# A change to a kernel

A Trainium2 kernel in Tile for eight cores. Each change is traced through the code before it is run; then its result is given, and at the end why.

## The inputs

From the reference program:

~~~python
D_MODEL = 1024
BATCH = 1
SEQ = 1024
DEPTH = 1
EXPAND = 2
D_MIX = EXPAND * D_MODEL
HEAD_DIM = 64
D_SSD = D_MIX // 2
D_SB = D_MIX - D_SSD
N_SSD_HEADS = D_SSD // HEAD_DIM
N_SB_HEADS = D_SB // HEAD_DIM
SSD_GROUPS = 2
SSD_STATE = 128
CONV_WIDTH = 4
D_CONV = D_SSD + 2 * SSD_GROUPS * SSD_STATE
SSD_CHUNK = 128
SB_BLOCK = 128
D_FF = -(-8 * D_MODEL // (3 * 256)) * 256
N_MOD = 6
EPS = 1e-6
IN_SPLITS = [int(s) for s in np.cumsum([D_SSD, D_CONV, N_SSD_HEADS, D_SB, D_SB])]
D_IN_PROJ = IN_SPLITS[-1] + D_SB
kernel_name = "hymba_ssd_stickbreaking_adaln_block"
_drawn_inputs = setup_float32
def setup_float32(seed: int = 0) -> dict:
    key = jax.random.key(0)
    ks = jax.random.split(key, 24)
    f32 = jnp.float32
    nrm = lambda k, shape, s: jax.random.normal(k, shape, f32) * s
    dt0 = jnp.exp(jax.random.uniform(ks[8], (DEPTH, N_SSD_HEADS), f32,
                                     float(np.log(1e-3)), float(np.log(1e-1))))
    dt_bias = dt0 + jnp.log(-jnp.expm1(-dt0))
    return {
        "x": nrm(ks[0], (BATCH, SEQ, D_MODEL), 1.0),
        "c": nrm(ks[1], (BATCH, D_MODEL), 1.0),
        "w_ada": nrm(ks[2], (DEPTH, D_MODEL, N_MOD * D_MODEL), 0.5 * D_MODEL ** -0.5),
        "b_ada": nrm(ks[3], (DEPTH, N_MOD * D_MODEL), 0.01),
        "norm1_w": 1.0 + nrm(ks[4], (DEPTH, D_MODEL), 0.02),
        "w_in": nrm(ks[5], (DEPTH, D_MODEL, D_IN_PROJ), D_MODEL ** -0.5),
        "conv_w": nrm(ks[6], (DEPTH, CONV_WIDTH, D_CONV), CONV_WIDTH ** -0.5),
        "conv_b": nrm(ks[7], (DEPTH, D_CONV), 0.01),
        "dt_bias": dt_bias,
        "a_log": jnp.log(jax.random.uniform(ks[9], (DEPTH, N_SSD_HEADS), f32, 1.0, 16.0)),
        "d_skip": 1.0 + nrm(ks[10], (DEPTH, N_SSD_HEADS), 0.02),
        "ssd_norm_w": 1.0 + nrm(ks[11], (DEPTH, D_SSD), 0.02),
        "q_norm_w": 1.0 + nrm(ks[12], (DEPTH, HEAD_DIM), 0.02),
        "k_norm_w": 1.0 + nrm(ks[13], (DEPTH, HEAD_DIM), 0.02),
        "w_out": nrm(ks[14], (DEPTH, D_MIX, D_MODEL), D_MIX ** -0.5),
        "norm2_w": 1.0 + nrm(ks[15], (DEPTH, D_MODEL), 0.02),
        "w_gate": nrm(ks[16], (DEPTH, D_MODEL, D_FF), D_MODEL ** -0.5),
        "w_up": nrm(ks[17], (DEPTH, D_MODEL, D_FF), D_MODEL ** -0.5),
        "w_down": nrm(ks[18], (DEPTH, D_FF, D_MODEL), D_FF ** -0.5),
    }
def setup_float32(seed=0):
    import zlib
    import numpy as np
    out = dict(_drawn_inputs(seed))
    spreads = {}
    factors = {'b_ada': 4.602,
     'norm1_w': 8.0,
     'conv_b': 47.218,
     'd_skip': 64.0,
     'ssd_norm_w': 24.376,
     'q_norm_w': 8.0,
     'k_norm_w': 8.0,
     'norm2_w': 8.0}
    for name, (base, spread) in spreads.items():
        noise = np.random.default_rng([zlib.crc32(name.encode()), seed]).standard_normal(out[name].shape)
        drawn = base * np.exp(spread * noise) if base else spread * noise
        out[name] = __import__('jax').numpy.asarray(drawn.astype(out[name].dtype))
    for name, factor in factors.items():
        out[name] = (out[name] * factor).astype(out[name].dtype)
    return out
def setup_inputs():
    return {k: jnp.asarray(v).astype(jnp.bfloat16) for k, v in setup_float32(0).items()}
~~~

## The kernel

This version passes the check below.

~~~python
from concourse import mybir
import concourse.bass as bass
import contextlib
F = mybir.dt.float32
B = mybir.dt.bfloat16
A = mybir.ActivationFunctionType
O = mybir.AluOpType
AX = mybir.AxisListType
RG = [list(range(8))]
MESH = ("core_a", "core_b", "hbm")
EPS = 1e-6
def input_shard_spec():
    return {
        "c": (None, MESH),
        "w_ada": (None, MESH, None),
        "dt_bias": (None, MESH),
        "a_log": (None, MESH),
        "d_skip": (None, MESH),
    }
def rev(ap):
    (ps, pn), (s, n) = ap.ap
    return bass.AP(ap.tensor, ap.offset + s * (n - 1), [[ps, pn], [-s, n]])
def kernel(tc, ins, outs):
    nc = tc.nc
    out = outs[0]
    sy, ac, ve, gp, pe = nc.sync, nc.scalar, nc.vector, nc.gpsimd, nc.tensor
    x = ins["x"][0]
    w_in = ins["w_in"][0]
    w_ada = ins["w_ada"][0]
    hs = lambda half: slice(half * 512, (half + 1) * 512)
    NOSYNC = mybir.DependencyInfo(mybir.DependencyClass.NoSync, mybir.DependencyReason.DATA)
    SYNC = mybir.DependencyInfo(mybir.DependencyClass.Sync, mybir.DependencyReason.DATA)
    SETOF = {A.Sigmoid: "sig", A.Softplus: "sp", A.Exp: "exp", A.Silu: "silu"}
    def preload(func):
        act(tiny[:], cs[:], func)
    phase = {"set": None, "cur": [], "prev": []}
    def act(dst, src, func, **kw):
        i = ac.activation(dst, src, func, **kw)
        s = SETOF[func]
        if s != phase["set"]:
            phase["set"], phase["prev"], phase["cur"] = s, phase["cur"], []
        for nm in phase["prev"]:
            tc.add_manual_dep(i.ins, nm, NOSYNC, reason="table order")
        phase["cur"].append(i.ins.name)
        return i
    stream = []
    def chunk(dst, src, depth=3):
        i = sy.dma_start(out=dst, in_=src)
        if len(stream) >= depth:
            tc.add_manual_dep(i.ins, stream[-depth], SYNC, reason="paced weight stream")
        stream.append(i.ins.name)
    es = contextlib.ExitStack()
    cst = es.enter_context(tc.sbuf_pool(name="cst", bufs=1))
    xpp = es.enter_context(tc.sbuf_pool(name="xpp", bufs=1, side="right"))
    frcm = tc.sbuf_pool(name="front", bufs=1, side="right")
    frp = frcm.__enter__()
    early = tc.sbuf_pool(name="early", bufs=1, side="right")
    ea = early.__enter__()
    ident = cst.tile([128, 128], B, name="ident")
    gp.memset(ident[:], 0.0)
    gp.affine_select(out=ident[:], in_=ident[:], pattern=[[1, 128]], compare_op=O.not_equal, fill=1.0,
                     base=0, channel_multiplier=-1)
    mhalf = cst.tile([128, 16], F, name="mhalf")
    gp.memset(mhalf[:], -0.5)
    warm = cst.tile([128, 512], B, name="warm")
    ve.memset(warm[:], 0.0)
    alog = cst.tile([128, 2], B, name="alog")
    cw = cst.tile([128, 1], B, name="c_col")
    sy.dma_start(out=cw[:], in_=ins["c"][0].rearrange("(p o) -> p o", o=1))
    xp = [xpp.tile([128, 2, 1024], B, name=f"xp{i}", tag="xp", bufs=4) for i in range(4)]
    xt = [xp[i // 2][:, i % 2, :] for i in range(8)]
    def xload(i):
        return sy.dma_start(out=xp[i][:], in_=x[i * 256:(i + 1) * 256, :].rearrange("(n p) d -> p n d", p=128))
    sy.dma_start(out=alog[:], in_=ins["a_log"][0].partition_broadcast(128))
    xload(0)
    wa1 = ea.tile([128, 2048], B, name="wa1")
    sy.dma_start(out=wa1[:], in_=w_ada[:, 0:2048])
    for i in range(1, 3):
        xload(i)
    pid = nc.sync.partition_id()
    g = pid // 4
    wt = {}
    cols = {"k": 3600 + pid * 128, "q": 2576 + pid * 128, "v": 4624 + pid * 128,
            "x": 1024 + pid * 128, "B": 2048 + g * 128, "C": 2304 + g * 128, "z": pid * 128}
    def wcols(c0, n=128):
        return w_in[:, bass.ds(c0, n)].rearrange("(k p) d -> p k d", p=128)
    def wload(n):
        wt[n] = ea.tile([128, 8, 128], B, name="w_" + n)
        return sy.dma_start(out=wt[n][:], in_=wcols(cols[n]))
    rows = ea.tile([128, 128], B, name="rows")
    ve.memset(rows[:], 0.0)
    rows2 = ea.tile([128, 128], B, name="rows2")
    ve.memset(rows2[:], 0.0)
    r128 = lambda v: v.rearrange("(r p) -> r p", p=128)
    sy.dma_start(out=rows[0:48, :], in_=r128(ins["b_ada"][0]))
    sy.dma_start(out=rows[48:56, :], in_=r128(ins["norm1_w"][0]))
    dtb = cst.tile([128, 2], B, name="dtb")
    dsk = cst.tile([128, 1], B, name="dsk")
    ones = cst.tile([128, 128], B, name="ones")
    ve.memset(ones[:], 1.0)
    U = cst.tile([128, 128], B, name="U")
    gp.affine_select(out=U[:], in_=ones[:], pattern=[[1, 128]], compare_op=O.is_ge, fill=0.0,
                     base=0, channel_multiplier=-1)
    mneg = cst.tile([128, 128], B, name="mneg")
    gp.memset(mneg[:], 0.0)
    gp.affine_select(out=mneg[:], in_=mneg[:], pattern=[[1, 128]], compare_op=O.is_ge, fill=-1e30,
                     base=0, channel_multiplier=-1)
    hb = cst.tile([128, 2], B, name="hb")
    ve.memset(hb[:], 0.0)
    ve.memset(hb[0:64, 0:1], 1.0)
    ve.memset(hb[64:128, 1:2], 1.0)
    ps = es.enter_context(tc.psum_pool(name="ps", bufs=1))
    cnt = [0]
    def pt(tag, shape=(128, 512), dt=F, bufs=1):
        cnt[0] += 1
        return ps.tile(list(shape), dt, tag=tag, name=f"{tag}_{cnt[0]}", bufs=bufs)
    mmt = lambda: pt("mm", bufs=2)
    lgt = lambda dt=F: pt("lg", (128, 1024), dt, bufs=2)
    tpt = lambda: pt("tp", (128, 1024), B)
    avt = lambda: pt("av")
    wp = mmt()
    for i in range(15):
        pe.matmul(wp[:], lhsT=warm[:, 0:128], rhs=warm[:], start=True, stop=True)
    cs = cst.tile([128, 1], F, name="cs")
    tiny = cst.tile([128, 1], F, name="tiny")
    act(cs[:], cw[:], A.Exp, scale=-1.0)
    ve.tensor_scalar(out=cs[:], in0=cs[:], scalar1=1.0, scalar2=None, op0=O.add)
    ve.reciprocal(cs[:], cs[:])
    aa = cst.tile([128, 2], F, name="aa")
    act(aa[:], alog[:], A.Exp)
    csf = cst.tile([128, 1], F, name="csf")
    ve.tensor_tensor(out=csf[:], in0=cs[:], in1=cw[:], op=O.mult)
    csil = cst.tile([128, 2], B, name="csil")
    ve.tensor_copy(csil[:, 0:1], csf[:])
    ve.tensor_tensor(out=csil[:, 1:2], in0=csf[:], in1=csil[:, 0:1], op=O.subtract)
    def mods(wa, n, nm):
        mp = avt()
        for j in range(n):
            pe.matmul(mp[:, 2 * j:2 * j + 2], lhsT=wa[j // 8][:, (j % 8) * 128:(j % 8 + 1) * 128], rhs=csil[:], start=True, stop=True)
        mine = cst.tile([128, n], F, name="mine" + nm)
        last = ve.tensor_reduce(out=mine[:], in_=mp[:, 0:2 * n].rearrange("p (j t) -> p j t", t=2), axis=AX.X, op=O.add)
        every = cst.tile([128, 8, n], F, name="every" + nm)
        with tc.collective(replica_groups=RG, shared_outs=[every[:]], sems=1) as cc:
            (recv,) = cc.sems
            inc = cc.remote_dma_broadcast_einops(every[:], mine[:], remote_sem=recv, repeat="R p f -> S p R f")
            cc.wait_inc(recv, inc, acquire=[every[:]])
        return last, every
    def modsum(every, n, nm):
        md = cst.tile([128, n], F, name="md" + nm)
        ve.tensor_reduce(out=md[:], in_=every[:].rearrange("p r j -> p j r"), axis=AX.X, op=O.add)
        return md
    ss = cst.tile([128, 8], F, name="ss")
    rs = cst.tile([128, 8], F, name="rs")
    rsh = cst.tile([128, 8], B, name="rsh")
    dg = ea.tile([128, 8, 128], B, name="dg")
    junk = ea.tile([128, 2, 1024], B, name="junk")
    def invsqrt(dst, src, n, scale, eps=EPS):
        ve.tensor_scalar(out=dst, in0=src, scalar1=scale, scalar2=eps, op0=O.mult, op1=O.add)
        gp.tensor_tensor(out=dst, in0=dst, in1=mhalf[:, 0:n], op=O.pow)
    def xnorm(i0, both=False):
        ac.activation(junk[:, 1, :], xt[i0], A.Square, accum_out=ss[:, i0:i0 + 1])
        if both:
            ac.activation(junk[:, 0, :], xt[i0 + 1], A.Square, accum_out=ss[:, i0 + 1:i0 + 2])
        else:
            ve.scalar_tensor_tensor(out=junk[:, 0, :], in0=xt[i0 + 1], scalar=1.0, in1=xt[i0 + 1], op0=O.mult,
                                    op1=O.mult, accum_out=ss[:, i0 + 1:i0 + 2])
        sl = slice(i0, i0 + 2)
        invsqrt(rs[:, sl], ss[:, sl], 2, 1.0 / 1024)
        if not both:
            diagrs(i0)
    def diagrs(i0):
        for i in (i0, i0 + 1):
            ve.tensor_scalar(out=dg[:, i, :], in0=ident[:], scalar1=rs[:, i:i + 1], scalar2=None, op0=O.mult)
    hT = ea.tile([128, 8, 1024], B, name="hT")
    def xtrans(half, dst):
        for j in range(4):
            i = half * 4 + j
            for k in dst:
                pe.matmul(dst[k][:, j * 128:(j + 1) * 128], lhsT=xt[i][:, k * 128:(k + 1) * 128], rhs=dg[:, i, :],
                          start=True, stop=True)
    def xtk(half, dst):
        for k in dst:
            for j in range(4):
                i = half * 4 + j
                pe.matmul(dst[k][:, j * 128:(j + 1) * 128], lhsT=xt[i][:, k * 128:(k + 1) * 128], rhs=dg[:, i, :],
                          start=True, stop=True)
    def evac(half, dst):
        for k in dst:
            if k in (2, 3, 5, 7):
                ve.tensor_scalar(out=hT[:, k, hs(half)], in0=dst[k], scalar1=a1[:, k:k + 1], scalar2=sh1[:, k:k + 1],
                                 op0=O.mult, op1=O.add)
            else:
                ac.activation(hT[:, k, hs(half)], dst[k], A.Identity, scale=a1[:, k:k + 1], bias=sh1[:, k:k + 1])
    def six():
        l0, l1 = lgt(), lgt()
        t0, v0 = pt("tp"), avt()
        return {0: l0[:, 0:512], 1: l0[:, 512:1024], 2: l1[:, 0:512], 3: l1[:, 512:1024], 4: t0[:], 5: v0[:]}
    xnorm(0)
    last, every1 = mods([wa1[:, 0:1024], wa1[:, 1024:2048]], 16, "1")
    i = xload(3)
    tc.add_manual_dep(i.ins, last.ins.name, SYNC, reason="exchange first")
    rp = tpt()
    pe.transpose(rp[:, 0:128], rows[:], ident[:])
    col1 = cst.tile([128, 56], F, name="col1")
    ve.tensor_copy(col1[:], rp[:, 0:56])
    wt["dt"] = ea.tile([128, 8, 2], B, name="w_dt")
    i = sy.dma_start(out=wt["dt"][:], in_=wcols(2560 + pid * 2, 2))
    tc.add_manual_dep(i.ins, last.ins.name, SYNC, reason="exchange first")
    for n in ("k", "q"):
        i = wload(n)
        tc.add_manual_dep(i.ins, last.ins.name, SYNC, reason="exchange first")
    sy.dma_start(out=dtb[:], in_=ins["dt_bias"][0].partition_broadcast(128))
    xnorm(2)
    d0 = six()
    d0[6], d0[7] = mmt()[:], mmt()[:]
    xtrans(0, d0)
    for i in range(4):
        xtk(0, {k: d0[k] for k in (7, 6, 5)})
    xnorm(4)
    xnorm(6, True)
    ET = mybir.EngineType
    fixed = tc.manual_schedule(engines={ET.PE, ET.Activation, ET.DVE})
    fixed.__enter__()
    md1 = modsum(every1, 16, "1")
    sh1 = cst.tile([128, 8], F, name="sh1")
    a1 = cst.tile([128, 8], F, name="a1")
    ve.tensor_tensor(out=sh1[:], in0=md1[:, 0:8], in1=col1[:, 0:8], op=O.add)
    ve.tensor_tensor(out=a1[:], in0=md1[:, 8:16], in1=col1[:, 8:16], op=O.add)
    ve.scalar_tensor_tensor(out=a1[:], in0=a1[:], scalar=1.0, in1=col1[:, 48:56], op0=O.add, op1=O.mult)
    evac(0, {k: d0[k] for k in range(4)})
    diagrs(6)
    evac(0, {k: d0[k] for k in range(4, 8)})
    sy.dma_start(out=rows2[56:64, :], in_=r128(ins["norm2_w"][0]))
    sy.dma_start(out=rows2[64:72, :], in_=r128(ins["ssd_norm_w"][0]))
    for h in range(2):
        sy.dma_start(out=rows2[72:73, h * 64:(h + 1) * 64], in_=ins["q_norm_w"][0:1, :])
        sy.dma_start(out=rows2[73:74, h * 64:(h + 1) * 64], in_=ins["k_norm_w"][0:1, :])
    for n in ("v", "x"):
        wload(n)
    ccol = [pid * 128, 1024 + g * 128, 1280 + g * 128]
    for j in range(3):
        sy.dma_start(out=rows2[75 + 4 * j:79 + 4 * j, :], in_=ins["conv_w"][0][:, bass.ds(ccol[j], 128)])
        sy.dma_start(out=rows2[87 + j:88 + j, :], in_=ins["conv_b"][0:1, bass.ds(ccol[j], 128)])
    for h in range(2):
        sy.dma_start(out=dsk[h * 64:(h + 1) * 64, :], in_=ins["d_skip"][0][h:h + 1].partition_broadcast(64))
    for n in ("B", "C", "z"):
        wload(n)
    wa2 = []
    for i in range(2):
        t = xpp.tile([128, 2, 1024], B, name=f"wa2_{i}", tag="xp", bufs=4)
        sy.dma_start(out=t[:].rearrange("p a b -> p (a b)"), in_=w_ada[:, 2048 + i * 2048:4096 + i * 2048])
        wa2 += [t[:, 0, :], t[:, 1, :]]
    xown = cst.tile([128, 1024], B, name="xown")
    sy.dma_start(out=xown[:], in_=x[bass.ds(pid * 128, 128), :])
    wo = [cst.tile([128, 4, 1024], B, name=f"wo{i}", tag="wo", bufs=4) for i in range(4)]
    for i in range(4):
        chunk(wo[i][:], ins["w_out"][0].rearrange("(k p) d -> p k d", p=128)[:, 4 * i:4 * i + 4, :], 2)
    mixcm = tc.sbuf_pool(name="mixp", bufs=1)
    mix = mixcm.__enter__()
    smask = mix.tile([128, 1024], B, name="smask")
    gp.memset(smask[:], 0.0)
    gp.affine_select(out=smask[:, 896:1024], in_=smask[:, 896:1024], pattern=[[-1, 128]],
                     compare_op=O.is_gt, fill=1.0, base=0, channel_multiplier=1)
    Ts = [frp.tile([128, 1025], F, name=f"T{i}") for i in range(3)]
    for t in Ts:
        gp.memset(t[:, 1024:1025], 1.0)
    def proj(n, half):
        p = mmt()
        for k in range(8):
            pe.matmul(p[:], lhsT=wt[n][:, k, :], rhs=hT[:, k, hs(half)], start=(k == 0), stop=(k == 7))
        return p
    ce2 = lambda t: t[:].rearrange("p (c e) -> p c e", e=2)
    bc3 = lambda t: t[:].unsqueeze(1).to_broadcast([128, 8, 2])
    dtr = cst.tile([128, 16], F, name="dtr")
    dtv = cst.tile([128, 16], F, name="dtv")
    adt = cst.tile([128, 16], F, name="adt")
    ah = cst.tile([128, 2, 16], B, name="ah")
    ahn = cst.tile([128, 2, 16], B, name="ahn")
    def timestep(dtp, t):
        if True:
            for k in range(8):
                pe.matmul(dtp[:, 2 * t:2 * t + 2], lhsT=hT[:, k, t * 128:(t + 1) * 128], rhs=wt["dt"][:, k, :],
                          start=(k == 0), stop=(k == 7))
        if t < 7:
            return
        ve.tensor_tensor(out=ce2(dtr), in0=dtp[:, 0:16].rearrange("p (c e) -> p c e", e=2), in1=bc3(dtb), op=O.add)
        act(dtv[:], dtr[:], A.Softplus)
    def adecay():
        ve.scalar_tensor_tensor(out=ce2(adt), in0=ce2(dtv), scalar=-1.0, in1=bc3(aa), op0=O.mult, op1=O.mult)
        ve.tensor_copy(ah[:, 0, :], adt[:])
        ve.tensor_tensor(out=ah[:, 1, :], in0=adt[:], in1=ah[:, 0, :], op=O.subtract)
        ve.tensor_scalar(out=ahn[:], in0=ah[:], scalar1=-1.0, scalar2=None, op0=O.mult)
    col = cst.tile([128, 128], F, name="col")
    qkw = cst.tile([128, 1], F, name="qkw")
    def columns():
        rp = tpt()
        pe.transpose(rp[:, 0:128], rows2[:], ident[:])
        ve.tensor_copy(col[:], rp[:, 0:128])
        ve.tensor_tensor(out=qkw[:], in0=col[:, 72:73], in1=col[:, 73:74], op=O.mult)
    khat = mix.tile([128, 1024], B, name="khat")
    qraw = mix.tile([128, 1024], B, name="qraw")
    kraw = mix.tile([128, 1024], B, name="kraw", tag="kraw")
    nrq = cst.tile([128, 16], F, name="nrq")
    sqs, rr = {}, {}
    def raw(nm, dst, half, eng=None, mid=None):
        p = mmt()
        for k in range(8):
            if mid:
                mid(k)
            pe.matmul(p[:], lhsT=wt[nm][:, k, :], rhs=hT[:, k, hs(half)], start=(k == 0), stop=(k == 7))
        return lambda: rawcopy(nm, dst, half, eng, p)
    def rawcopy(nm, dst, half, eng, p):
        if eng is ac:
            ac.copy(dst[:, hs(half)], p[:])
        else:
            ve.tensor_copy(dst[:, hs(half)], p[:])
        sq = mix.tile([128, 512], B, name="sq", tag="sq", bufs=2)
        if half:
            ac.activation(sq[:], p[:], A.Square)
        else:
            ve.tensor_tensor(out=sq[:], in0=dst[:, hs(half)], in1=dst[:, hs(half)], op=O.mult)
        sqs[nm, half] = sq
    def sums(nm, half):
        p = avt()
        sq = sqs[nm, half]
        for t in range(4):
            pe.matmul(p[:, 2 * t:2 * t + 2], lhsT=sq[:, t * 128:(t + 1) * 128], rhs=hb[:], start=True, stop=True)
        r = cst.tile([128, 8], F, name=f"r{nm}{half}")
        invsqrt(r[:], p[:, 0:8], 8, 1.0 / 64)
        rr[nm, half] = r
    khl = {}
    def ksplit(half):
        r = rr["k", half]
        rhl = khl[half] = cst.tile([128, 2, 8], B, name=f"rkhl{half}")
        ve.tensor_copy(rhl[:, 0, :], r[:])
        ve.tensor_tensor(out=rhl[:, 1, :], in0=r[:], in1=rhl[:, 0, :], op=O.subtract)
    def kscale(half):
        rhl = khl[half]
        p = pt("tp")
        for t in range(4):
            for u in range(2):
                for h in range(2):
                    pe.matmul(p[64 * h:64 * h + 64, t * 128:(t + 1) * 128],
                              lhsT=rhl[:, u, 2 * t + h:2 * t + h + 1].to_broadcast([128, 64]), rhs=ident[:],
                              start=(u == 0), stop=(u == 1))
        ve.scalar_tensor_tensor(out=khat[:, hs(half)], in0=kraw[:, hs(half)], scalar=qkw[:], in1=p[:],
                                op0=O.mult, op1=O.mult)
    def qscale(half):
        ve.tensor_scalar(out=nrq[:, 8 * half:8 * half + 8], in0=rr["q", half][:], scalar1=-0.125, scalar2=None,
                         op0=O.mult)
    nacs = cst.tile([128, 16], F, name="nacs")
    dst_ = cst.tile([128, 16], F, name="dst_")
    dec = cst.tile([128, 16], F, name="dec")
    def cums():
        acp = avt()
        for j, lt in enumerate((U, ones)):
            for t in range(2):
                pe.matmul(acp[:, 16 * j:16 * j + 16], lhsT=lt[:], rhs=ah[:, t, :], start=(t == 0), stop=(t == 1))
        ve.tensor_scalar(out=nacs[:], in0=acp[:, 0:16], scalar1=-1.0, scalar2=None, op0=O.mult)
        ve.tensor_tensor(out=dst_[:], in0=acp[:, 16:32], in1=nacs[:], op=O.add)
        ve.tensor_copy(dec[:], acp[:, 16:32])
    def cexps():
        act(dec[:], dec[:], A.Exp)
        act(dst_[:], dst_[:], A.Exp)
    E1 = mix.tile([128, 16, 128], B, name="E1")
    Ld = mix.tile([128, 16, 128], B, name="Ld")
    dps = {}
    def decays(pair):
        p = lgt()
        for q in range(2):
            q4 = 2 * pair + q
            for j in range(4):
                ce = q4 * 4 + j
                for t in range(2):
                    pe.matmul(p[:, q * 512 + j * 128:q * 512 + (j + 1) * 128],
                              lhsT=ah[:, t, ce:ce + 1].to_broadcast([128, 128]), rhs=U[:],
                              start=(j == 0 and t == 0), stop=(t == 1), skip_group_check=True)
        c8 = slice(pair * 8, pair * 8 + 8)
        act(E1[:, c8, :], p[:].rearrange("p (j l) -> p j l", j=8), A.Exp)
        dps[pair] = p
    def masked(pair):
        p = dps[pair]
        for q in range(2):
            q4 = 2 * pair + q
            o = p[:, q * 512:(q + 1) * 512]
            for t in range(2):
                pe.matmul(o, lhsT=U[:], rhs=ahn[:, t, q4 * 4:q4 * 4 + 4].unsqueeze(2).to_broadcast([128, 4, 128]),
                          start=False, stop=True, skip_group_check=True)
            pe.matmul(o, lhsT=ident[:], rhs=mneg[:].unsqueeze(1).to_broadcast([128, 4, 128]),
                      start=False, stop=True, skip_group_check=True)
    def lexp(pair):
        act(Ld[:, pair * 8:pair * 8 + 8, :], dps[pair][:].rearrange("p (j l) -> p j l", j=8), A.Exp)
    diag = mix.tile([128, 12, 128], B, name="diag")
    def diagonals():
        for j in range(12):
            ve.tensor_scalar(out=diag[:, j, :], in0=ident[:], scalar1=col[:, 75 + j:76 + j], scalar2=None, op0=O.mult)
    vt = mix.tile([128, 8, 128], B, name="vt")
    def vproj(hh):
        p = mmt()
        for t in range(4):
            tt = hh * 4 + t
            for k in range(8):
                pe.matmul(p[:, t * 128:(t + 1) * 128], lhsT=hT[:, k, tt * 128:(tt + 1) * 128], rhs=wt["v"][:, k, :],
                          start=(k == 0), stop=(k == 7))
        ac.copy(vt[:, hh * 4:hh * 4 + 4, :], p[:].rearrange("p (t d) -> p t d", t=4))
    us = {}
    def uproj(n, half):
        if half == 0:
            us[n] = mix.tile([128, 1028], B, name="u" + n, tag="u", bufs=3)
            gp.memset(us[n][:, 0:4], 0.0)
        p = proj(n, half)
        ac.copy(us[n][:, 4 + half * 512:4 + (half + 1) * 512], p[:])
    def a2a(src, nm):
        dst = cst.tile([128, 8, 128], B, name=nm)
        with tc.collective(replica_groups=RG, shared_outs=[dst[:]], sems=1) as cc:
            (recv,) = cc.sems
            inc = cc.remote_dma_broadcast_einops(dst[:], src[:], remote_sem=recv, rearrange="R p (S f) -> S p R f")
            cc.wait_inc(recv, inc, acquire=[dst[:]])
        return dst
    gm = cst.tile([128, 32], F, name="gm")
    a2 = cst.tile([128, 8], F, name="a2")
    g1, sh2, g2 = gm[:, 0:8], gm[:, 8:16], gm[:, 24:32]
    wgv = ins["w_gate"][0].rearrange("(k p) f -> p k f", p=128)
    wuv = ins["w_up"][0].rearrange("(k p) f -> p k f", p=128)
    wdv = ins["w_down"][0].rearrange("(k p) d -> p k d", p=128)
    groups = [(0, 4), (4, 4), (8, 4), (12, 4), (16, 4), (20, 2)]
    gu = {}
    wd = []
    wdk = lambda k: wd[0][:, k, :] if k < 8 else wd[1][:, k - 8, :]
    def load_gu(pool, i):
        f0, nf = groups[i]
        gu[i] = []
        for nm, v in (("g", wgv), ("u", wuv)):
            t = pool.tile([128, 8, nf * 128], B, name=f"w{nm}{i}")
            for c0 in range(0, nf * 128, 256):
                chunk(t[:, :, c0:c0 + 256], v[:, :, f0 * 128 + c0:f0 * 128 + c0 + 256])
            gu[i].append(lambda k, f, t=t: t[:, k, f * 128:(f + 1) * 128])
    def load_g0():
        gu[0] = []
        for nm, v in (("g", wgv), ("u", wuv)):
            ts = []
            for c in range(2):
                t = xpp.tile([128, 2, 1024], B, name=f"w{nm}0_{c}", tag="xp", bufs=4)
                t = t[:].rearrange("p a (b f) -> p (a b) f", f=256)
                chunk(t, v[:, :, c * 256:(c + 1) * 256])
                ts.append(t)
            gu[0].append(lambda k, f, ts=ts: ts[f // 2][:, k, (f % 2) * 128:(f % 2 + 1) * 128])
    def open_weights():
        wA = es.enter_context(tc.sbuf_pool(name="wA", bufs=1, side="right"))
        for i in range(1, 4):
            load_gu(wA, i)
        wd.append(wA.tile([128, 8, 1024], B, name="wd0"))
        for i in range(0, 8, 2):
            chunk(wd[0][:, i:i + 2, :], wdv[:, i:i + 2, :])
    oT = mix.tile([128, 1024], B, name="oT")
    ws, wTs, ti = {}, {}, [0]
    def front(qb):
        n = (qb + 1) * 128
        zp = [lgt() for _ in range(2)]
        for c0 in range(0, n, 512):
            c1 = min(n, c0 + 512)
            for h in range(2):
                hp = slice(64 * h, 64 * h + 64)
                pe.matmul(zp[h][:, c0:c1], lhsT=qraw[hp, qb * 128:(qb + 1) * 128], rhs=khat[hp, c0:c1],
                          start=True, stop=True)
        for h in range(2):
            sp = frp.tile([128, 1024], F, name="sp", tag="sp", bufs=4)
            T = Ts[ti[0] % 3]
            ti[0] += 1
            w = ws[qb, h] = mix.tile([128, n], B, name=f"w{qb}_{h}")
            o = 1024 - n
            act(sp[:, 0:n], zp[h][:, 0:n], A.Sigmoid, scale=nrq[:, 2 * qb + h:2 * qb + h + 1])
            ve.tensor_tensor_scan(out=rev(T[:, o:1024]), data0=rev(sp[:, 0:n]), data1=rev(smask[:, o:1024]),
                                  initial=1.0, op0=O.mult, op1=O.max)
            gp.tensor_tensor(out=w[:], in0=T[:, o + 1:1025], in1=T[:, o:1024], op=O.subtract)
    def turn(qb, late=True):
        n = (qb + 1) * 128
        if late:
            for h in range(2):
                w = ws[qb, h]
                wT = wTs[qb, h] = mix.tile([128, 1024], B, name="wT", tag="wT", bufs=4)
                tp = lgt(B)
                for kb in range(qb + 1):
                    pe.transpose(tp[:, kb * 128:(kb + 1) * 128], w[:, kb * 128:(kb + 1) * 128], ident[:])
                if h:
                    ve.tensor_copy(wT[:, 0:n], tp[:, 0:n])
                else:
                    ac.copy(wT[:, 0:n], tp[:, 0:n])
            return
        wT = mix.tile([128, 1024], B, name="wT", tag="wT", bufs=4)
        tp = tpt()
        for h in range(2):
            wTs[qb, h] = wT[:, 512 * h:512 * h + n]
            for kb in range(qb + 1):
                pe.transpose(tp[:, 512 * h + kb * 128:512 * h + (kb + 1) * 128], ws[qb, h][:, kb * 128:(kb + 1) * 128],
                             ident[:])
        two = lambda t: t[:].rearrange("p (h n) -> p h n", h=2)[:, :, 0:n]
        ac.copy(two(wT), two(tp))
    def values(qb):
        ap_ = avt()
        for h in range(2):
            for kb in range(qb + 1):
                pe.matmul(ap_[64 * h:64 * h + 64, 0:128], lhsT=vt[:, kb, 64 * h:64 * h + 64],
                          rhs=wTs[qb, h][:, kb * 128:(kb + 1) * 128], start=(kb == 0), stop=(kb == qb))
        ve.tensor_copy(oT[:, qb * 128:(qb + 1) * 128], ap_[:, 0:128])
    conv = {}
    zs = mix.tile([128, 1024], B, name="zs")
    def zproj(half):
        p = proj("z", half)
        ac.copy(zs[:, hs(half)], p[:])
    def convolve(j, half):
        n = "xBC"[j]
        if half == 0:
            conv[n] = mix.tile([128, 1024], B, name="cv" + n)
        p = mmt()
        for t in range(4):
            o = 1 + t + half * 512
            pe.matmul(p[:], lhsT=diag[:, 4 * j + t, :], rhs=us[n][:, o:o + 512], start=(t == 0), stop=(t == 3))
        act(conv[n][:, hs(half)], p[:], A.Silu, bias=col[:, 87 + j:88 + j])
    slot = lambda nm: mix.tile([128, 1028], B, name=nm, tag="u", bufs=3)[:, 0:1024].rearrange("p (c d) -> p c d", c=8)
    flat = lambda t: t.rearrange("p c d -> p (c d)")
    v8 = lambda t: t.rearrange("p (m d) -> p m d", d=64)
    sd = {}
    def natural(hh):
        if hh == 0:
            sd["xdt"], sd["x2"], sd["Bn"] = slot("xdt"), slot("x2"), slot("Bn")
        m8 = slice(hh * 8, hh * 8 + 8)
        tp = pt("mm", (128, 1024), B, bufs=2)
        for c in range(4):
            cc_ = hh * 4 + c
            pe.transpose(tp[:, c * 128:(c + 1) * 128], conv["x"][:, cc_ * 128:(cc_ + 1) * 128], ident[:])
        for c in range(4):
            cc_ = hh * 4 + c
            pe.transpose(tp[:, 512 + c * 128:512 + (c + 1) * 128], conv["B"][:, cc_ * 128:(cc_ + 1) * 128], ident[:])
        bc = lambda t: t[:, m8].unsqueeze(2).to_broadcast([128, 8, 64])
        ve.tensor_tensor(out=v8(flat(sd["xdt"])[:, hs(hh)]), in0=v8(tp[:, 0:512]), in1=bc(dtv), op=O.mult)
        ac.copy(flat(sd["Bn"])[:, hs(hh)], tp[:, 512:1024])
        gp.tensor_tensor(out=v8(flat(sd["x2"])[:, hs(hh)]), in0=v8(flat(sd["xdt"])[:, hs(hh)]), in1=bc(dst_), op=O.mult)
    S = mix.tile([128, 8, 128], F, name="S")
    Sb = mix.tile([128, 8, 128], B, name="Sb")
    gp.memset(S[:, 0, :], 0.0)
    def states(hh):
        p = mmt()
        for j in range(4):
            c = hh * 4 + j
            pe.matmul(p[:, j * 128:(j + 1) * 128], lhsT=sd["Bn"][:, c, :], rhs=sd["x2"][:, c, :], start=True, stop=True)
        for j in range(4):
            c = hh * 4 + j
            if c == 7:
                break
            for e in range(2):
                es_ = slice(64 * e, 64 * e + 64)
                ve.scalar_tensor_tensor(out=S[:, c + 1, es_], in0=S[:, c, es_], scalar=dec[:, 2 * c + e:2 * c + e + 1],
                                        in1=p[:, j * 128 + 64 * e:j * 128 + 64 * e + 64], op0=O.mult, op1=O.add)
        ac.copy(Sb[:, hh * 4:hh * 4 + 4, :], S[:, hh * 4:hh * 4 + 4, :])
    Ld4 = Ld[:].rearrange("p (c e) l -> p c e l", e=2)
    E14 = E1[:].rearrange("p (c e) l -> p c e l", e=2)
    def scores(hh):
        c4 = slice(hh * 4, hh * 4 + 4)
        p = mmt()
        for j in range(4):
            sl = slice((hh * 4 + j) * 128, (hh * 4 + j + 1) * 128)
            pe.matmul(p[:, j * 128:(j + 1) * 128], lhsT=conv["B"][:, sl], rhs=conv["C"][:, sl], start=True, stop=True)
        for e in range(2):
            ve.tensor_tensor(out=Ld4[:, c4, e, :], in0=p[:].rearrange("p (c l) -> p c l", c=4), in1=Ld4[:, c4, e, :],
                             op=O.mult)
    def cdecay():
        CT3 = conv["C"][:].rearrange("p (c l) -> p c l", c=8)
        gp.tensor_tensor(out=E14[:, :, 0, :], in0=CT3, in1=E14[:, :, 0, :], op=O.mult)
        ve.tensor_tensor(out=E14[:, :, 1, :], in0=CT3, in1=E14[:, :, 1, :], op=O.mult)
    def yout(hh):
        if hh == 0:
            sd["yT"] = mix.tile([128, 1024], B, name="yT", tag="kraw")
        yT = sd["yT"]
        p = mmt()
        for j in range(4):
            c = hh * 4 + j
            for e in range(2):
                es_ = slice(64 * e, 64 * e + 64)
                o = p[es_, j * 128:(j + 1) * 128]
                pe.matmul(o, lhsT=sd["xdt"][:, c, es_], rhs=Ld4[:, c, e, :], start=True, stop=False)
                pe.matmul(o, lhsT=Sb[:, c, es_], rhs=E14[:, c, e, :], start=False, stop=True)
        yt0 = mix.tile([128, 512], B, name="yt0", tag="sq", bufs=2)
        ve.scalar_tensor_tensor(out=yt0[:], in0=conv["x"][:, hs(hh)], scalar=dsk[:], in1=p[:], op0=O.mult, op1=O.add)
        ve.tensor_tensor(out=yT[:, hs(hh)], in0=yt0[:], in1=zs[:, hs(hh)], op=O.mult)
    d1 = six()
    xtk(1, d1)
    late = {6: lgt()[:, 0:512], 7: lgt()[:, 0:512]}
    evac(1, d1)
    dtp = avt()
    def mid1(k):
        if k == 4:
            xtk(1, late)
            evac(1, late)
        if k >= 4:
            timestep(dtp, k - 4)
    def mid2(k):
        if k in (1, 2, 3, 4):
            timestep(dtp, k + 3)
    f = raw("k", kraw, 0, ac, mid1)
    preload(A.Softplus)
    f()
    f = raw("q", qraw, 0, None, mid2)
    preload(A.Exp)
    adecay()
    sums("k", 0)
    decays(0)
    f()
    decays(1)
    cums()
    columns()
    sums("q", 0)
    ksplit(0)
    masked(0)
    lexp(0)
    kscale(0)
    masked(1)
    cexps()
    lexp(1)
    preload(A.Sigmoid)
    qscale(0)
    diagonals()
    front(3)
    f = raw("k", kraw, 1, ac)
    f()
    front(2)
    f = raw("q", qraw, 1, ac)
    sums("k", 1)
    front(1)
    f()
    vproj(0)
    sums("q", 1)
    ksplit(1)
    front(0)
    kscale(1)
    qscale(1)
    front(7)
    front(6)
    _, every2 = mods(wa2, 32, "2")
    vproj(1)
    load_g0()
    uproj("x", 0)
    front(5)
    uproj("x", 1)
    uproj("B", 0)
    front(4)
    uproj("B", 1)
    uproj("C", 0)
    uproj("C", 1)
    preload(A.Silu)
    zproj(0)
    zproj(1)
    early.__exit__(None, None, None)
    frcm.__exit__(None, None, None)
    open_weights()
    convolve(0, 0)
    convolve(0, 1)
    turn(3, False)
    convolve(1, 0)
    convolve(1, 1)
    natural(0)
    values(3)
    turn(2, False)
    natural(1)
    convolve(2, 0)
    convolve(2, 1)
    values(2)
    states(0)
    turn(1, False)
    act(zs[:], zs[:], A.Silu)
    scores(0)
    states(1)
    values(1)
    cdecay()
    turn(7)
    scores(1)
    yout(0)
    yout(1)
    Y = a2a(sd["yT"], "Yall")
    turn(6)
    values(7)
    turn(5)
    values(6)
    turn(4)
    values(5)
    turn(0)
    values(4)
    values(0)
    md2 = modsum(every2, 32, "2")
    ve.tensor_tensor(out=gm[:], in0=md2[:], in1=col1[:, 16:48], op=O.add)
    ve.scalar_tensor_tensor(out=a2[:], in0=gm[:, 16:24], scalar=1.0, in1=col[:, 56:64], op0=O.add, op1=O.mult)
    fixed.__exit__(None, None, None)
    Os = a2a(oT, "Oall")
    def rbcast(r, n, nm):
        rhl = cst.tile([128, 2, n], B, name="hl" + nm)
        ve.tensor_copy(rhl[:, 0, :], r[:])
        ve.tensor_tensor(out=rhl[:, 1, :], in0=r[:], in1=rhl[:, 0, :], op=O.subtract)
        p = avt()
        for j in range(n):
            for u in range(2):
                pe.matmul(p[:, j * 128:(j + 1) * 128], lhsT=rhl[:, u, j:j + 1].to_broadcast([128, 128]), rhs=ident[:],
                          start=(u == 0), stop=(u == 1))
        return p
    ysq = mix.tile([128, 1028], B, name="ysq", tag="u", bufs=3)[:, 0:1024].rearrange("p (c d) -> p c d", c=8)
    ac.activation(ysq, Y[:], A.Square)
    gnp = avt()
    for gg in range(2):
        for r in range(4):
            pe.matmul(gnp[:, gg:gg + 1], lhsT=ysq[:, 4 * gg + r, :], rhs=ones[:, 0:1], start=(r == 0), stop=(r == 3))
    gr = cst.tile([128, 2], F, name="gr")
    invsqrt(gr[:], gnp[:, 0:2], 2, 1.0 / 512)
    grb = rbcast(gr, 2, "g")
    Yn = cst.tile([128, 8, 128], B, name="Yn")
    for r in range(8):
        ve.scalar_tensor_tensor(out=Yn[:, r, :], in0=Y[:, r, :], scalar=col[:, 64 + r:65 + r], in1=grb[:, (r // 4) * 128:(r // 4 + 1) * 128],
                                op0=O.mult, op1=O.mult)
    mps = [mmt(), mmt()]
    def out_proj(src, k0, each=None):
        for dd in range(8):
            for k in range(8):
                pe.matmul(mps[dd // 4][:, (dd % 4) * 128:(dd % 4 + 1) * 128],
                          lhsT=wo[(k0 + k) // 4][:, k % 4, dd * 128:(dd + 1) * 128], rhs=src[:, k, :],
                          start=(k0 == 0 and k == 0 and dd % 4 == 0), stop=(k0 == 8 and k == 7), skip_group_check=True)
            if each:
                each(dd)
    out_proj(Yn, 0)
    mixcm.__exit__(None, None, None)
    fin = es.enter_context(tc.sbuf_pool(name="fin", bufs=1))
    xoT = fin.tile([128, 8, 128], B, name="xoT")
    tpx = tpt()
    for k in range(8):
        pe.transpose(tpx[:, k * 128:(k + 1) * 128], xown[:, k * 128:(k + 1) * 128], ident[:])
    ac.copy(xoT[:].rearrange("p k t -> p (k t)"), tpx[:])
    for i in (4, 5):
        load_gu(fin, i)
    wd.append(fin.tile([128, 14, 1024], B, name="wd1"))
    for i in range(0, 14, 2):
        chunk(wd[1][:, i:i + 2, :], wdv[:, 8 + i:10 + i, :])
    x1 = fin.tile([128, 8, 128], F, name="x1")
    x1q = fin.tile([128, 8, 128], B, name="x1q")
    def residual(dd):
        ve.scalar_tensor_tensor(out=x1[:, dd, :], in0=mps[dd // 4][:, (dd % 4) * 128:(dd % 4 + 1) * 128],
                                scalar=g1[:, dd:dd + 1], in1=xoT[:, dd, :], op0=O.mult, op1=O.add)
        ac.activation(x1q[:, dd, :], x1[:, dd, :], A.Square)
    out_proj(Os, 8, residual)
    sp2 = avt()
    for k in range(8):
        pe.matmul(sp2[:, 0:1], lhsT=x1q[:, k, :], rhs=ones[:, 0:1], start=(k == 0), stop=(k == 7))
    r2 = fin.tile([128, 1], F, name="r2")
    invsqrt(r2[:], sp2[:, 0:1], 1, 1.0 / 1024)
    r2b = rbcast(r2, 1, "r2")
    h2 = fin.tile([128, 8, 128], B, name="h2")
    for k in range(8):
        h2f = fin.tile([128, 128], F, name="h2f", tag="h2f", bufs=3)
        ve.scalar_tensor_tensor(out=h2f[:], in0=x1[:, k, :], scalar=a2[:, k:k + 1], in1=r2b[:, 0:128],
                                op0=O.mult, op1=O.mult)
        ac.activation(h2[:, k, :], h2f[:], A.Identity, bias=sh2[:, k:k + 1])
    actT = fin.tile([128, 22, 128], B, name="actT")
    for i, (f0, nf) in enumerate(groups):
        pp = lgt()
        for wgt, o in ((gu[i][0], 0), (gu[i][1], 512)):
            for f in range(nf):
                for k in range(8):
                    pe.matmul(pp[:, o + f * 128:o + (f + 1) * 128], lhsT=wgt(k, f), rhs=h2[:, k, :],
                              start=(k == 0), stop=(k == 7))
        sg = fin.tile([128, 512], F, name="sgl", tag="sgl", bufs=2)
        act(sg[:, 0:nf * 128], pp[:, 0:nf * 128], A.Silu)
        ve.tensor_tensor(out=actT[:, f0:f0 + nf, :].rearrange("p f t -> p (f t)"), in0=pp[:, 512:512 + nf * 128],
                         in1=sg[:, 0:nf * 128], op=O.mult)
    ov = out[0].rearrange("(n p) d -> p n d", p=128)
    for dq in range(4):
        mp = mmt()
        tpo = tpt()
        for d in range(2):
            dd = dq * 2 + d
            for k in range(22):
                pe.matmul(mp[:, d * 128:(d + 1) * 128], lhsT=wdk(k)[:, dd * 128:(dd + 1) * 128], rhs=actT[:, k, :],
                          start=(k == 0), stop=(k == 21))
            x2o = fin.tile([128, 128], B, name="x2o", tag="x2o", bufs=2)
            ve.scalar_tensor_tensor(out=x2o[:], in0=mp[:, d * 128:(d + 1) * 128], scalar=g2[:, dd:dd + 1],
                                    in1=x1[:, dd, :], op0=O.mult, op1=O.add)
            pe.transpose(tpo[:, d * 128:(d + 1) * 128], x2o[:], ident[:])
        res = fin.tile([128, 256], B, name=f"res{dq}")
        ve.tensor_copy(res[:], tpo[:, 0:256])
        ogt = cst.tile([128, 4, 1024], B, name=f"og{dq}", tag="wo", bufs=4)
        og = ogt[:, 0:2, :].rearrange("p a (b f) -> p (a b) f", f=256)
        with tc.collective(replica_groups=RG, shared_outs=[og], sems=1) as cc:
            (recv,) = cc.sems
            inc = cc.remote_dma_broadcast_einops(og, res[:], remote_sem=recv, repeat="R p f -> S p R f")
            cc.wait_inc(recv, inc, acquire=[og])
        sy.dma_start(out=ov[:, :, dq * 256:(dq + 1) * 256], in_=og)
    es.close()
~~~

## The check

Each version is built for the chip and then run in the instruction-level simulator with its race detector on. The run must end, and the outputs must be finite and agree with the reference within bounds. A version can fail by a data race, a semaphore race, a deadlock, NaN or inf, wrong values, a read of memory that it has not written, or a refusal by the build. The simulator fills memory that was never written with NaN and refuses most reads of bytes that still belong to an earlier tile. Tile gives a tile its slot at its first write; tiles of one tag take their slots in the order in which the code first writes them, while other ready work may be reordered; a deadlock over slots is found when the kernel is built. The race detector takes semaphore waits and drains, with what follows from them, as order. Queue order serves between TensorE's matmuls and transposes, except in the row-tile case below; on another engine it does not order a compute instruction's write after an earlier compute instruction's read, whatever the distance. It also counts as data races, when nothing orders them, two engines on one PSUM bank and 32-partition quadrant, reads included; two matmuls from different row tiles of one tiling mode into one bank and quadrant; and two Pool instructions in which different Q7 cores both read or both write the same 16 partitions, the cores being counted from each operand's start partition. A wait on an engine's compute instruction covers its earlier compute instructions. Most reads of SBUF or PSUM bytes last written under another tensor's name are refused, padding included.

## Change 1, to the kernel above

~~~diff
--- before.py
+++ after.py
@@ -153,7 +153,8 @@
     rs = cst.tile([128, 8], F, name="rs")
     rsh = cst.tile([128, 8], B, name="rsh")
     dg = ea.tile([128, 8, 128], B, name="dg")
-    junk = ea.tile([128, 2, 1024], B, name="junk")
+    hT = ea.tile([128, 8, 1024], B, name="hT")
+    junk = hT[:, 6:8, :]
     def invsqrt(dst, src, n, scale, eps=EPS):
         ve.tensor_scalar(out=dst, in0=src, scalar1=scale, scalar2=eps, op0=O.mult, op1=O.add)
         gp.tensor_tensor(out=dst, in0=dst, in1=mhalf[:, 0:n], op=O.pow)
@@ -171,7 +172,6 @@
     def diagrs(i0):
         for i in (i0, i0 + 1):
             ve.tensor_scalar(out=dg[:, i, :], in0=ident[:], scalar1=rs[:, i:i + 1], scalar2=None, op0=O.mult)
-    hT = ea.tile([128, 8, 1024], B, name="hT")
     def xtrans(half, dst):
         for j in range(4):
             i = half * 4 + j
@@ -297,8 +297,8 @@
         pe.transpose(rp[:, 0:128], rows2[:], ident[:])
         ve.tensor_copy(col[:], rp[:, 0:128])
         ve.tensor_tensor(out=qkw[:], in0=col[:, 72:73], in1=col[:, 73:74], op=O.mult)
-    khat = mix.tile([128, 1024], B, name="khat")
-    qraw = mix.tile([128, 1024], B, name="qraw")
+    khat = mix.tile([128, 1024], B, name="khat", tag="khat")
+    qraw = mix.tile([128, 1024], B, name="qraw", tag="qraw")
     kraw = mix.tile([128, 1024], B, name="kraw", tag="kraw")
     nrq = cst.tile([128, 16], F, name="nrq")
     sqs, rr = {}, {}
@@ -504,10 +504,14 @@
                           rhs=wTs[qb, h][:, kb * 128:(kb + 1) * 128], start=(kb == 0), stop=(kb == qb))
         ve.tensor_copy(oT[:, qb * 128:(qb + 1) * 128], ap_[:, 0:128])
     conv = {}
+    def scale_wo():
+        for k in range(8):
+            ve.tensor_scalar(out=wo[k // 4][:, k % 4, :], in0=wo[k // 4][:, k % 4, :], scalar1=col[:, 64 + k:65 + k],
+                             scalar2=None, op0=O.mult)
     zs = mix.tile([128, 1024], B, name="zs")
     def zproj(half):
         p = proj("z", half)
-        ac.copy(zs[:, hs(half)], p[:])
+        act(zs[:, hs(half)], p[:], A.Silu)
     def convolve(j, half):
         n = "xBC"[j]
         if half == 0:
@@ -518,12 +522,13 @@
             pe.matmul(p[:], lhsT=diag[:, 4 * j + t, :], rhs=us[n][:, o:o + 512], start=(t == 0), stop=(t == 3))
         act(conv[n][:, hs(half)], p[:], A.Silu, bias=col[:, 87 + j:88 + j])
     slot = lambda nm: mix.tile([128, 1028], B, name=nm, tag="u", bufs=3)[:, 0:1024].rearrange("p (c d) -> p c d", c=8)
+    old = lambda nm, tag: mix.tile([128, 1024], B, name=nm, tag=tag)[:].rearrange("p (c d) -> p c d", c=8)
     flat = lambda t: t.rearrange("p c d -> p (c d)")
     v8 = lambda t: t.rearrange("p (m d) -> p m d", d=64)
     sd = {}
     def natural(hh):
         if hh == 0:
-            sd["xdt"], sd["x2"], sd["Bn"] = slot("xdt"), slot("x2"), slot("Bn")
+            sd["xdt"], sd["x2"], sd["Bn"] = slot("xdt"), old("x2", "qraw"), old("Bn", "khat")
         m8 = slice(hh * 8, hh * 8 + 8)
         tp = pt("mm", (128, 1024), B, bufs=2)
         for c in range(4):
@@ -624,8 +629,7 @@
     f = raw("k", kraw, 1, ac)
     f()
     front(2)
-    f = raw("q", qraw, 1, ac)
-    sums("k", 1)
+    f = raw("q", qraw, 1, ac, lambda k: sums("k", 1) if k == 6 else None)
     front(1)
     f()
     vproj(0)
@@ -633,57 +637,57 @@
     ksplit(1)
     front(0)
     kscale(1)
+    vproj(1)
+    front(7)
     qscale(1)
-    front(7)
+    uproj("x", 0)
     front(6)
     _, every2 = mods(wa2, 32, "2")
-    vproj(1)
     load_g0()
-    uproj("x", 0)
+    uproj("x", 1)
     front(5)
-    uproj("x", 1)
     uproj("B", 0)
+    uproj("B", 1)
     front(4)
-    uproj("B", 1)
     uproj("C", 0)
     uproj("C", 1)
     preload(A.Silu)
+    convolve(0, 0)
+    convolve(0, 1)
+    scale_wo()
+    convolve(1, 0)
+    convolve(1, 1)
+    natural(0)
+    convolve(2, 0)
+    natural(1)
+    convolve(2, 1)
     zproj(0)
+    states(0)
+    cdecay()
+    scores(0)
     zproj(1)
     early.__exit__(None, None, None)
     frcm.__exit__(None, None, None)
     open_weights()
-    convolve(0, 0)
-    convolve(0, 1)
+    states(1)
+    scores(1)
     turn(3, False)
-    convolve(1, 0)
-    convolve(1, 1)
-    natural(0)
+    yout(0)
+    turn(7)
+    yout(1)
+    Y = a2a(sd["yT"], "Yall")
     values(3)
     turn(2, False)
-    natural(1)
-    convolve(2, 0)
-    convolve(2, 1)
+    values(7)
+    turn(6)
+    turn(5)
     values(2)
-    states(0)
     turn(1, False)
-    act(zs[:], zs[:], A.Silu)
-    scores(0)
-    states(1)
-    values(1)
-    cdecay()
-    turn(7)
-    scores(1)
-    yout(0)
-    yout(1)
-    Y = a2a(sd["yT"], "Yall")
-    turn(6)
-    values(7)
-    turn(5)
     values(6)
     turn(4)
     values(5)
     turn(0)
+    values(1)
     values(4)
     values(0)
     md2 = modsum(every2, 32, "2")
@@ -701,6 +705,15 @@
                 pe.matmul(p[:, j * 128:(j + 1) * 128], lhsT=rhl[:, u, j:j + 1].to_broadcast([128, 128]), rhs=ident[:],
                           start=(u == 0), stop=(u == 1))
         return p
+    def out_proj(dst, w0, k0, k1, src, each=None):
+        for dd in range(8):
+            for k in range(k0, k1):
+                pe.matmul(dst[:, dd * 128:(dd + 1) * 128],
+                          lhsT=wo[(w0 + k) // 4][:, k % 4, dd * 128:(dd + 1) * 128], rhs=src[:, k, :],
+                          start=(k == k0), stop=(k == k1 - 1))
+            if each:
+                each(dd)
+    yp = [lgt(), lgt()]
     ysq = mix.tile([128, 1028], B, name="ysq", tag="u", bufs=3)[:, 0:1024].rearrange("p (c d) -> p c d", c=8)
     ac.activation(ysq, Y[:], A.Square)
     gnp = avt()
@@ -710,20 +723,16 @@
     gr = cst.tile([128, 2], F, name="gr")
     invsqrt(gr[:], gnp[:, 0:2], 2, 1.0 / 512)
     grb = rbcast(gr, 2, "g")
-    Yn = cst.tile([128, 8, 128], B, name="Yn")
-    for r in range(8):
-        ve.scalar_tensor_tensor(out=Yn[:, r, :], in0=Y[:, r, :], scalar=col[:, 64 + r:65 + r], in1=grb[:, (r // 4) * 128:(r // 4 + 1) * 128],
-                                op0=O.mult, op1=O.mult)
-    mps = [mmt(), mmt()]
-    def out_proj(src, k0, each=None):
-        for dd in range(8):
-            for k in range(8):
-                pe.matmul(mps[dd // 4][:, (dd % 4) * 128:(dd % 4 + 1) * 128],
-                          lhsT=wo[(k0 + k) // 4][:, k % 4, dd * 128:(dd + 1) * 128], rhs=src[:, k, :],
-                          start=(k0 == 0 and k == 0 and dd % 4 == 0), stop=(k0 == 8 and k == 7), skip_group_check=True)
-            if each:
-                each(dd)
-    out_proj(Yn, 0)
+    grs = cst.tile([128, 256], F, name="grs")
+    ac.copy(grs[:], grb[:, 0:256])
+    out_proj(yp[0], 0, 0, 4, Y)
+    out_proj(yp[1], 0, 4, 8, Y)
+    x1 = cst.tile([128, 8, 128], F, name="x1")
+    xtmp = S
+    for t, gg in ((x1, 0), (xtmp, 1)):
+        ve.tensor_tensor(out=t[:], in0=yp[gg][:].rearrange("p (d t) -> p d t", d=8),
+                         in1=grs[:, gg * 128:(gg + 1) * 128].unsqueeze(1).to_broadcast([128, 8, 128]), op=O.mult)
+    ve.tensor_tensor(out=x1[:], in0=x1[:], in1=xtmp[:], op=O.add)
     mixcm.__exit__(None, None, None)
     fin = es.enter_context(tc.sbuf_pool(name="fin", bufs=1))
     xoT = fin.tile([128, 8, 128], B, name="xoT")
@@ -736,13 +745,16 @@
     wd.append(fin.tile([128, 14, 1024], B, name="wd1"))
     for i in range(0, 14, 2):
         chunk(wd[1][:, i:i + 2, :], wdv[:, 8 + i:10 + i, :])
-    x1 = fin.tile([128, 8, 128], F, name="x1")
+    for dd in range(8):
+        ve.scalar_tensor_tensor(out=x1[:, dd, :], in0=x1[:, dd, :], scalar=g1[:, dd:dd + 1], in1=xoT[:, dd, :],
+                                op0=O.mult, op1=O.add)
+    po = lgt()
     x1q = fin.tile([128, 8, 128], B, name="x1q")
     def residual(dd):
-        ve.scalar_tensor_tensor(out=x1[:, dd, :], in0=mps[dd // 4][:, (dd % 4) * 128:(dd % 4 + 1) * 128],
-                                scalar=g1[:, dd:dd + 1], in1=xoT[:, dd, :], op0=O.mult, op1=O.add)
+        ve.scalar_tensor_tensor(out=x1[:, dd, :], in0=po[:, dd * 128:(dd + 1) * 128],
+                                scalar=g1[:, dd:dd + 1], in1=x1[:, dd, :], op0=O.mult, op1=O.add)
         ac.activation(x1q[:, dd, :], x1[:, dd, :], A.Square)
-    out_proj(Os, 8, residual)
+    out_proj(po, 8, 0, 8, Os, residual)
     sp2 = avt()
     for k in range(8):
         pe.matmul(sp2[:, 0:1], lhsT=x1q[:, k, :], rhs=ones[:, 0:1], start=(k == 0), stop=(k == 7))
~~~

### Trace

1. The hunks, in order:
- `junk` becomes `hT[:, 6:8, :]`, and `hT` is created earlier; its later creation goes.
- `khat` and `qraw` get tags.
- `scale_wo` is new: it multiplies `wo[0]` and `wo[1]` in place by `col[:, 64:72]`.
- `zproj` applies Silu straight from PSUM, and the later `act(zs...)` goes.
- `natural` puts `x2` on tag "qraw" and `Bn` on tag "khat"; only `xdt` stays on "u".
- `sums("k", 1)` moves inside the q projection at k == 6.
- The calls from `kscale(1)` to `values(0)` are reordered, `qscale(1)` and `front(7)` among them.
- `out_proj` gets a destination and ranges; `yp`, `grs`, `x1` in cst and `xtmp = S` replace `Yn` and `mps`; the residual reads `po` and `x1`.

2. `junk`: could the squares overwrite projection data? `xnorm(6, True)` is the last writer of `junk` and is issued before `evac(0, ...)` writes `hT[:, 6, 0:512]` and `hT[:, 7, 0:512]`. `evac(1, late)` fills the other halves before the projections reach k = 6 and 7, because `mid1` calls it at k == 4. The bytes have one tile name, so the write-after-write orders are tracked. The outputs of the squares are never read. Closed.

3. Tags "khat" and "qraw": [128, 1024] bf16, the same 2048 bytes per partition as the new `Bn` and `x2`. The last reader of `khat` and `qraw` is the matmul of `front(4)`. `natural(0)` comes later, after `convolve(1, 1)`. The release therefore waits only on earlier TensorE work. On tag "u" the three slots hold ux, uB and uC; `xdt` is the fourth tile and follows both `convolve(0, ...)` calls, the readers of ux. `ysq` is the fifth and follows `convolve(1, 1)`. Closed.

4. `scale_wo`: w_out rows 128k to 128k+127 lie in `wo[k // 4][:, k % 4, :]`, and `col[:, 64 + k]` holds the same rows of `ssd_norm_w`, from `rows2[64:72]`. k = 0 touches `wo[0]` row 0, k = 4 `wo[1]` row 0, k = 7 `wo[1]` row 3. `columns()` runs earlier, so `col` is written. The group factor moves to `grs` after the product, which is the same algebra. Input and output are the same elements, so the Trainium skill's VectorE warning about partially overlapping operands does not apply. Closed.

5. `sums("k", 1)` at k == 6: its matmuls go to the av bank, while the open q group accumulates in an mm bank. The Trainium skill's PSUM page has a first matmul clear bits only in its own bank, so the q group keeps its sum. `sqs["k", 1]` exists, because `f()` for k ran before `front(2)`. Closed.

6. The reordered calls, with the columns of `nrq`. The tile is [128, 16]. `qscale(half)` writes `nrq[:, 8 * half:8 * half + 8]`: half 0 gives 0 to 7, half 1 gives 8 to 15. `front(qb)` reads `scale=nrq[:, 2 * qb + h:2 * qb + h + 1]`.
- `front(3)` reads columns 6 and 7; `front(0)` reads 0 and 1. `qscale(0)` stands before all of `front(3)` to `front(0)`.
- `front(7)` reads columns 14 and 15; `front(4)` reads 8 and 9.

The new order is `kscale(1)`, `vproj(1)`, `front(7)`, `qscale(1)`, `uproj("x", 0)`, `front(6)`.

7. Does another line write columns 14 and 15 before `front(7)`? The only writer of `nrq` is the `ve.tensor_scalar` in `qscale`, called with 0 and with 1. No memset covers the tile. Could the scheduler move `qscale(1)` ahead? Dependencies follow code order: at the read there is no earlier writer of these columns, and the later write becomes a write that waits for the read. Besides, `manual_schedule` is open over PE, Activation and DVE. So the Sigmoid of `front(7)` reads two columns that nothing has written. `nrq` sits in `cst`, a pool open for the whole kernel with a tag of its own, so no earlier tile left data there; the simulator holds its never-written fill. This is met on every schedule.

8. What follows: the scale is NaN, so `sp` for qb = 7 is NaN, and the scan, `w7_0` and `w7_1`, and `oT[:, 896:1024]` are computed from it. `front(6)` reads columns 12 and 13 after `qscale(1)` and is sound.

9. wT slots, four of them. Tiles in order: 3; 7h0, 7h1; 2; 6h0, 6h1; 5h0, 5h1; 1; 4h0, 4h1; 0h0, 0h1. At `turn(5)` the second tile needs the slot of block 2, whose reader `values(2)` comes later. The waiting instruction is the DVE copy; the transposes of `turn(5)` need only lg slots. TensorE goes on to `values(2)`, whose av bank was freed by the earlier copy of `values(7)`. So the slot comes free. The ACT copy of `turn(1)` likewise waits on `values(6)`, and the DVE copy of `turn(4)` on `values(5)`, each reachable by TensorE. No cycle.

10. State path and gates: `convolve(2, 1)` precedes `cdecay()` and `scores(0)`; `states(0)` follows `natural(1)`; `zproj(1)` precedes both `yout` calls, and `preload(A.Silu)` precedes `zproj`. `hT` and `w_z` are read before `early.__exit__`. All written first.

11. Output side: `yp` takes both lg slots, each 4 KiB, and each 128-column group stays in one bank. `xtmp = S` is written after the last read of `S`, the `Sb` copy in `states(1)`, and read before `mixcm.__exit__`. `po` waits for the release of a `yp` tile by the DVE multiplies, which precede it. `x1` is read and written at identical elements. Sound.

12. The retagging, the slot waits and the new output projection close. The reversal of `front(7)` and `qscale(1)` does not: columns 14 and 15 of `nrq` are read before their only writer, with certainty. The NaN downstream is the consequence of that read. The forecast is a failure by a read of never-written memory.

Verdict before the run: it reads memory that it has not written, or goes out of bounds (chance of passing: 3 in 100).

### Result

The version read memory that it had not written, or went out of bounds.

~~~text
concourse.bass_interp.WorkerFailure: Worker process crashed during simulation: 1 (exit code 1), 2 (exit code 1), 3 (exit code 1), 4 (exit code 1), 5 (exit code 1), 6 (exit code 1), 7 (exit code 1), 8 (exit code 1)
Worker 1 raised RuntimeError: Attempt to read data for sbuf tensor nrq_413 (id: 68) accessed memory that's uninitialized
(The other workers' errors are in this exception's `raised`, and on stderr.)
~~~

## Trying a fix

Step 6 and step 7 found this fault. The message's `nrq_413` is `nrq`: the Sigmoid of `front(7)` takes columns 14 and 15 as scale before `qscale(1)`, their only writer. `qscale(1)` has to run between `sums("q", 1)` and `front(7)`; swapping the two adjacent calls supplies this.

~~~diff
--- before.py
+++ after.py
@@ -639,6 +639,6 @@
     kscale(1)
     vproj(1)
+    qscale(1)
     front(7)
-    qscale(1)
     uproj("x", 0)
     front(6)
~~~

`qscale(1)` then writes columns 8 to 15 before `front(7)` to `front(4)` read them; `front(3)` to `front(0)` read 0 to 7, written by `qscale(0)`. Its input comes from `sums("q", 1)`, issued earlier, so the fixed DVE order gains no cycle, and no space is added. The wrong read stopped the run early, so a fault in the new tags or the `yp` path could still be hidden. None was found in the code. Chance of passing: 88 in 100.

The patched version passed the check.

The run confirms that `nrq[:, 14:16]` was the only thing in the way of a pass; it says nothing of the order of the other reordered calls taken singly, and the patched version was not run on a chip. The patch cures the fault, since the Sigmoid of `front(7)` now depends on the write it needs. It gives up only the place of `qscale(1)` behind `front(7)`.

## Why change 1 failed

The deciding rule comes from the code and the check: Tile derives dependencies from code order, so a read issued before its only writer has nothing to wait for, and the later write is ordered behind it. Before the change, `qscale(1)` stood directly ahead of `front(7)`.

A chip would be harmed too (not run): the Sigmoid would use whatever SBUF held as the scale of the last query block.

The trace in hindsight. The forecast was right, by the right cause: steps 6 and 7 decided it, with the columns counted and the single writer named.

Step 9 holds at "needs the slot of block 2, whose reader `values(2)` comes later": the second tile of `turn(5)` is the eighth, and with four slots in rotation it takes that of the fourth, block 2. It leaves out one like wait, the DVE copy of `turn(0)` on `values(1)`, which TensorE also reaches. Step 8's NaN chain was not reached, since the simulator refused the read itself.

Step 3 says too much in "The release therefore waits only on earlier TensorE work": a release depends on every accessor of the tile, and `rawcopy` also has the Vector engine read half 0 of `qraw` for the square. That read too stands long before `natural(0)`, so the step's conclusion is unharmed.

The patched version settles the open doubts for the simulator: the `qraw` and `khat` tags, `scale_wo`, and `S` reused as `xtmp` all stand in it unchanged.

To carry over. When calls that fill parts of one tile are reordered among calls that read it by a computed index, work out which columns each reader takes and check that their writer is still issued earlier.
